# A change to a kernel

A Trainium2 kernel in raw Bass. Each change is traced through the code before it is run; then its result is given, and at the end why.

## The inputs

From the reference program:

~~~python
D_MODEL = 1024
BATCH = 1
SEQ = 512
DEPTH = 2
CHUNK = 64
N_MIXERS = 3
Q_BLOCK = 128
EPS = 1e-6
ROPE_THETA = 10000.0
NEG = -1e30
H_A = 16
DH_A = 64
H_IDX = 8
D_IDX = 64
D_IDX_ROPE = 32
TOPK_MAX = 256
T5_BUCKETS = 32
T5_MAX_DIST = 128
A_IN = 3 * H_A * DH_A + H_IDX * D_IDX + D_IDX + H_IDX
H_B = 16
Q_LORA = 256
KV_LORA = 128
QK_NOPE = 64
QK_ROPE = 32
V_DIM = 64
B_DOWN = Q_LORA + KV_LORA + QK_ROPE
H_C = 16
DH_C = 64
LEFT_CHUNKS = 8
REL_MAX_PAST = 128
REL_SPAN = REL_MAX_PAST + CHUNK
D_FF = 2816
CONV_W = 3
N_A = (DEPTH + 2) // N_MIXERS
N_B = (DEPTH + 1) // N_MIXERS
N_C = DEPTH // N_MIXERS
kernel_name = 'hybrid_chunk_causal_dsa_mla_band_convffn'
_drawn_inputs = setup_inputs
def setup_inputs(seed: int = 0) -> dict:
    key = jax.random.key(seed)
    ks = iter(jax.random.split(key, 32))
    f32 = jnp.float32
    def dense(shape, fan_in):
        return jax.random.normal(next(ks), shape, f32) * fan_in ** -0.5
    def gain(shape):
        return 1.0 + 0.05 * jax.random.normal(next(ks), shape, f32)
    def small(shape, s):
        return s * jax.random.normal(next(ks), shape, f32)
    return {
        'x': jax.random.normal(next(ks), (BATCH, SEQ, D_MODEL), f32),
        'norm_mix': gain((DEPTH, D_MODEL)),
        'norm_ffn': gain((DEPTH, D_MODEL)),
        't5_bias': small((T5_BUCKETS, H_A), 0.5),
        'a_w_in': dense((N_A, D_MODEL, A_IN), D_MODEL),
        'a_q_norm': gain((N_A, DH_A)),
        'a_k_norm': gain((N_A, DH_A)),
        'a_kidx_norm': gain((N_A, D_IDX)),
        'a_w_out': dense((N_A, H_A * DH_A, D_MODEL), H_A * DH_A),
        'b_w_down': dense((N_B, D_MODEL, B_DOWN), D_MODEL),
        'b_q_a_norm': gain((N_B, Q_LORA)),
        'b_kv_a_norm': gain((N_B, KV_LORA)),
        'b_w_uq': dense((N_B, Q_LORA, H_B * (QK_NOPE + QK_ROPE)), Q_LORA),
        'b_w_ukv': dense((N_B, KV_LORA, H_B * (QK_NOPE + V_DIM)), KV_LORA),
        'b_q_norm': gain((N_B, QK_NOPE + QK_ROPE)),
        'b_k_norm': gain((N_B, QK_NOPE + QK_ROPE)),
        'b_w_out': dense((N_B, H_B * V_DIM, D_MODEL), H_B * V_DIM),
        'c_w_in': dense((N_C, D_MODEL, 3 * H_C * DH_C), D_MODEL),
        'c_q_norm': gain((N_C, DH_C)),
        'c_k_norm': gain((N_C, DH_C)),
        'c_rel_bias': small((N_C, H_C, REL_SPAN), 0.5),
        'c_w_out': dense((N_C, H_C * DH_C, D_MODEL), H_C * DH_C),
        'f_w_up': dense((DEPTH, D_MODEL, 2 * D_FF), D_MODEL),
        'f_conv_w': dense((DEPTH, CONV_W, 2 * D_FF), CONV_W),
        'f_conv_b': small((DEPTH, 2 * D_FF), 0.01),
        'f_w_down': dense((DEPTH, D_FF, D_MODEL), D_FF),
    }
def setup_inputs(seed=0):
    import zlib
    import numpy as np
    out = dict(_drawn_inputs(seed))
    spreads = {}
    factors = {'a_q_norm': 5.39,
     'a_k_norm': 5.29,
     'b_q_a_norm': 8.0,
     'b_kv_a_norm': 5.328,
     'b_q_norm': 8.0,
     'b_k_norm': 8.0,
     'f_conv_b': 5.37}
    for name, (base, spread) in spreads.items():
        noise = np.random.default_rng([zlib.crc32(name.encode()), seed]).standard_normal(out[name].shape)
        drawn = base * np.exp(spread * noise) if base else spread * noise
        out[name] = __import__('jax').numpy.asarray(drawn.astype(out[name].dtype))
    for name, factor in factors.items():
        out[name] = (out[name] * factor).astype(out[name].dtype)
    return out
~~~

## The kernel

This version passes the check below. Parts that the changes do not touch are left out, as marked.

~~~python
from contextlib import ExitStack
import numpy as np
import concourse.bass as bass
from concourse import mybir
F32 = mybir.dt.float32
F32R = mybir.dt.float32r
BF16 = mybir.dt.bfloat16
ALU = mybir.AluOpType
ACT = mybir.ActivationFunctionType
AX = mybir.AxisListType.X
P = 128
S = 512
D = 1024
KD = D // P
T = S // P
CHUNK = 64
EPS = 1e-6
# ... lines 18 to 22 left out
H = 16
DH = 64
PAIRS = H // 2
H_IDX = 8
D_IDX = 64
ROT = 32
# ... lines 29 to 32 left out
A_SMALL = D_IDX + H_IDX
A_IN = A_KI + A_SMALL
Q_LORA = 256
KV_LORA = 128
B_DOWN = Q_LORA + KV_LORA + ROT
DB = DH + ROT
QW = H * DB
FF = 2816
FT = FF // P
CT = 2 * FT
UP_STEPS = FT // 2
SLOT = 2048
BLOCK_N = [128 * (b + 1) for b in range(T)]
ROW = sum(BLOCK_N)
UNITS = 3 * PAIRS
HALVES = 4 * T
Q_HALVES = 2 * T
# ... lines 50 to 55 stand in the diff
V_KIDX = 36 + 4 * 2 * CT
# ... lines 57 to 63 stand in the diff
G_COLS = 36
U_A = 0
U_AOUT = U_A + 16
U_UP = [U_AOUT + KD, 0]
U_DOWN = [U_UP[0] + 2 * UP_STEPS, 0]
U_B = U_DOWN[0] + FT
U_BOUT = U_B + 6
U_UP[1] = U_BOUT + KD
# ... lines 72 to 81 left out
ORDER = {0: tuple(range(KD)), 1: (4, 5, 6, 7, 0, 1, 2, 3), 2: (2, 3, 0, 1, 4, 5, 6, 7),
# ... lines 83 to 87 left out
def unit_words(u):
    if u < U_AOUT:
        return 4 * A_CHUNKS[(u - U_A) // 2][1]
    if u < U_UP[0]:
        return D
    if u < U_DOWN[0]:
        return SLOT
    if u < U_B:
        return D
    if u < U_BOUT:
        return (4 * B_DOWN, 4 * B_DOWN, QW, QW, D, D)[u - U_B]
    if u < U_UP[1]:
        return D
    return SLOT if u < U_DOWN[1] else D
# ... lines 102 to 114 left out
class Chain:
    def __init__(self, eng, sem):
        self.eng, self.sem, self.count = eng, sem, 0
    def then_wait(self, ins):
        self.count += 1
        ins.then_inc(self.sem, 1)
        self.eng.wait_ge(self.sem, self.count)
def hybrid_layers_kernel(nc, xt, vectors, t5_bias, a_in_wide, a_in_small, a_w_out, b_w_down, b_w_uq,
# ... lines 123 to 125 left out
    with ExitStack() as ctx:
        def sb(name, shape, dt=F32, scope=ctx):
            return scope.enter_context(nc.sbuf_tensor(name, shape, dt))
        def sem(name):
            return ctx.enter_context(nc.semaphore(name))
        xT = sb("xT", [P, KD, S])
        raw = sb("raw", [P, 2, SLOT])
# ... lines 133 to 144 stand in the diff
        gain = vec[:, 0:G_COLS]
        conv = vec[:, G_COLS:G_COLS + 4 * 2 * CT].rearrange("p (j c) -> p j c", j=4)
        g_kidx = vec[:, V_KIDX:V_KIDX + D_IDX]
        g_bq = vec[:, V_KIDX + D_IDX:V_KIDX + D_IDX + ROT]
        g_bk = vec[:, V_KIDX + D_IDX + ROT:V_LAT]
        g_lat = vec[:, V_LAT:V_COLS]
        ident = con[:, 0:P]
        cos = con[:, P:P + T * HALF].rearrange("p (t f) -> p t f", t=T)
        sin = con[:, P + T * HALF:C_COLS].rearrange("p (t f) -> p t f", t=T)
        ones = sb("ones", [P, P])
        eps = sb("eps", [P, 1])
        warm = sb("warm", [P, 1])
        q_scale = sb("q_scale", [P, 2])
        std = sb("std", [P, T])
        rstd = sb("rstd", [P, T])
# ... lines 160 to 163 left out
        hr = sb("hr", [P, 2, H])
        hf = sb("hf", [P, 2, H])
# ... lines 166 to 172 stand in the diff
        sb("pad_level", [P, 112])
        with ExitStack() as scope:
            h_hi = sb("h_hi", [P, KD, S], F32R, scope)
            h_lo = sb("h_lo", [P, KD, S], F32R, scope)
# ... lines 177 to 184 stand in the diff
        sb("pad_h0", [P, S])
        probs2 = sb("probs2", [P, 2, S])
# ... lines 187 to 190 left out
        with ExitStack() as scope:
            qT = sb("qT", [P, 16, S], F32, scope)
# ... lines 193 to 199 left out
        ps = ctx.enter_context(nc.psum_tensor("ps", [P, 8, 512], F32))
        qi_tok = [act[:, 0:4], act[:, 4:8]]
        qiT, kiT = act[:, 16:20], act[:, 20]
        ki_tok = qT[:, 8:9, :].rearrange("p a (t n) -> p (a t) n", t=T)
        score = act[:, 21:24].rearrange("p a n -> p (a n)")
        a_tmp = qT[:, 9:16].rearrange("p a n -> p (a n)")
        work = a_tmp[:, 0:1152]
        mask = sb("mask", [P, ROW], BF16)
# ... lines 208 to 214 stand in the diff
        ki_feat = a_sq[0:A_SMALL, :]
        ki_raw = act[:, 21, 0:T * A_SMALL].rearrange("p (t n) -> p t n", t=T)
        qi_tmp = a_tmp[:, 3264:3520].rearrange("p (j n) -> p j n", j=2)
        bucket = v[0:32, 0, 0:640]
# ... lines 219 to 226 stand in the diff
        w_hi_upper, w_lo_upper = sem("w_hi_upper"), sem("w_lo_upper")
        w_hi_done = sem("w_hi_done")
        w_lo_done = sem("w_lo_done")
# ... lines 230 to 244 left out
        ss_ok = sem("ss_ok")
        std_ok, rstd_ok = sem("std_ok"), sem("rstd_ok")
# ... lines 247 to 284 left out
        f_t2 = [sem(f"f_t2{n}") for n in range(2)]
        f_t1 = [sem(f"f_t1{n}") for n in range(2)]
# ... lines 287 to 304 stand in the diff
        m_tp = sem("m_tp")
        v_ev = sem("v_ev")
# ... lines 307 to 314 left out
        def _(sp):
            def load(u, src, dst=None, k=None):
                s = u % 2 if k is None else k
                if not isinstance(u, int) or u >= 2:
                    sp.wait_ge(w_lo_done, u - 1)
                sp.dma_start(dst if dst is not None else raw[:, s, :], src).then_inc(w_raw[s], 16)
# ... lines 321 to 328 left out
            sp.wait_ge(w_lo_done, U_A + 1)
# ... lines 330 to 384 left out
        def _(pool):
# ... lines 386 to 392 left out
            def rotate(lead, x1, x2, c, s, done):
# ... lines 394 to 401 left out
                ins = pool.tensor_tensor(x2, x2, t2, ALU.add)
# ... lines 403 to 409 left out
            def sum_squares(n):
                for k in range(1, KD):
# ... lines 412 to 414 left out
                    total = sq[:, ORDER[n][0], :]
                    pool.tensor_tensor(total, total, sq[:, ORDER[n][k], :], ALU.add).then_inc(sq_sum, 1)
# ... lines 417 to 422 left out
            def normed(n, u):
                slot = u % 4
                for e in range(2):
                    if e == 0:
                        pool.wait_ge(r_ok[n], u + 1)
                    for p, (b, at, w) in enumerate(U_PARTS[u % 3]):
                        x = probs[slot][:, e, at:at + w]
                        ins = pool.tensor_scalar(x, x, inv_sum[:, slot, e, p:p + 1], 1.0, ALU.mult, ALU.mult)
                    ins.then_inc(p_ok[n], 1)
            for j, g in enumerate((g_bq, g_bk)):
                for a in range(2):
                    own = g[:, a * HALF:(a + 1) * HALF].unsqueeze(1).to_broadcast([P, T, HALF])
                    other = g[:, (1 - a) * HALF:(2 - a) * HALF].unsqueeze(1).to_broadcast([P, T, HALF])
                    pool.tensor_tensor(rope[:, 2 * j, :, a * HALF:(a + 1) * HALF], cos, own, ALU.mult)
                    chain.then_wait(pool.tensor_tensor(rope[:, 2 * j + 1, :, a * HALF:(a + 1) * HALF], sin, other,
# ... lines 438 to 450 stand in the diff
            sum_squares(2)
            def turned(x, j, t, done):
                n = x.shape[1]
                t1, t2 = (rope_tmp[:, a, 0:n * ROT].rearrange("p (h d) -> p h d", d=ROT) for a in range(2))
                by_cos, by_sin = (rope[:, 2 * j + a, t, :].unsqueeze(1).to_broadcast([P, n, ROT]) for a in range(2))
                pool.tensor_tensor(t1, x, by_cos, ALU.mult)
                chain.then_wait(pool.tensor_tensor(
# ... lines 458 to 474 stand in the diff
        @block.scalar
        def _(sc):
            chain = Chain(sc, act_seq)
            def hi(u, free=None, n=None, k=None):
                s = u % 2 if k is None else k
                n = unit_words(u) if n is None else n
                sc.wait_ge(w_raw[s], 8 * (u - s) + 16)
                if free is not None:
                    sc.wait_ge(*free)
                sc.activation(w_hi[:, s, 0:n], raw[:, s, 0:n], ACT.Copy).then_inc(w_hi_done, 1)
            def features_hi(n, k, gain_at):
                if n == 0:
                    sc.wait_ge(x_in[k // 2], 16)
                else:
                    sc.wait_ge(x_new[n], ORDER[n].index(k) + 1)
                sc.activation(h_hi[:, k, :], xT[:, k, :], ACT.Identity,
                              scale=gain[:, gain_at + k:gain_at + k + 1]).then_inc(hi_ok[n], 1)
            def square_of(n, k):
                sc.activation(sq[:, k, :], xT[:, k, :], ACT.Square).then_inc(sq_ok, 1)
            def table(function):
                chain.then_wait(sc.activation(warm[:], eps[:], function))
# ... lines 496 to 502 stand in the diff
                features_hi(0, k, G_MIX)
                if k < 2:
                    hi(k)
            sc.wait_ge(rows_mm, 1)
            sc.activation(bias_sb[:, 0:512], ps[0:H, 5, :], ACT.Copy).then_inc(rows_sb, 1)
            sc.activation(bias_sb[:, 512:640], ps[0:H, 6, 0:128], ACT.Copy).then_inc(rows_sb, 1)
            for k in range(KD):
                square_of(0, k)
                if k == 1:
                    sc.wait_ge(w_first, 16)
                    sc.wait_ge(pa_half, 1)
                    sc.activation(w_hi[:, 0, 0:D], raw[:, 0, 0:D], ACT.Copy).then_inc(w_first_hi, 1)
                if k == 2:
                    sc.wait_ge(w_raw[0], 32)
                    sc.activation(w_hi[:, 0, D:SLOT], raw[:, 0, D:SLOT], ACT.Copy).then_inc(w_hi_done, 1)
                if k == 4:
                    sc.wait_ge(ki_mm, 1)
                    sc.activation(ki_feat, ps[0:A_SMALL, 7, :], ACT.Copy).then_inc(ki_out, 1)
            hi(3, (ki_mm, 1))
# ... lines 522 to 527 stand in the diff
                nonlocal sqn
# ... lines 529 to 531 left out
                sc.activation(a_sq[:, 0:n], ps[:, t, 0:n], ACT.Square,
                              scale=rstd[:, t:t + 1]).then_inc(pa_sq, 1)
                sqn += 1
                sc.wait_ge(pa_ss, sqn)
                sc.activation(hr[:, 0, 0:8], hs[:, 0, 0:8], ACT.Sqrt, bias=eps[:, 0:1],
                              scale=1.0 / DH).then_inc(pa_root, 1)
            def turned_out(kind, half, t):
# ... lines 539 to 541 left out
                bank = ps[:, 4 + t, :].rearrange("p (h n) -> p h n", n=P)
                cols = slice(t * P, (t + 1) * P)
                if kind == "qi":
                    sc.activation(qiT[:, :, cols], bank, ACT.Copy).then_inc(tp_out, 1)
                elif kind == "ki":
                    sc.activation(kiT, ps[:, 4, :], ACT.Copy).then_inc(tp_out, 1)
                elif kind == "q":
                    sc.activation(qT[:, 4 * half:4 * half + 4, cols], bank, ACT.Identity,
                                  scale=q_scale[:, 0:1]).then_inc(tp_out, 1)
# ... lines 551 to 553 left out
            def exps(n, u, e):
                slot = u % 4
                sc.wait_ge(l_ok[n], 2 * u + e + 1)
                for p, (b, at, w) in enumerate(U_PARTS[u % 3]):
                    x = probs[slot][:, e, at:at + w]
                    ins = sc.activation(x, x, ACT.Exp, bias=neg_max[:, slot, e, p:p + 1], scale=-1.0,
                                        accum_out=sums[:, slot, e, p:p + 1])
# ... lines 561 to 640 left out
            def onto_residual(n, u0, tiles, n_next, gain_at, nxt):
# ... lines 642 to 645 left out
                if n_next < 4:
                    half = unit_words(nxt) // 2
                    sc.wait_ge(w_raw[0], 8 * nxt + 16)
                    sc.activation(w_hi[:, 0, D:D + half], raw[:, 0, D:D + half], ACT.Copy).then_inc(w_hi_upper, 1)
                    order = ORDER[n_next]
                    for j, k in enumerate(order):
# ... lines 652 to 654 left out
                        if j == KD - 2:
                            hi(nxt, (r_done[n], KD), half)
                    for k in order[-2:]:
                        square_of(n_next, k)
# ... lines 659 to 665 stand in the diff
                def tap2(i, q, first):
# ... lines 667 to 670 left out
                    sc.activation(cv[:, q, :], u_in[:, q, 2:2 + S], ACT.Identity,
                                  bias=conv[:, 3, bass.ds(ch, 1)], scale=conv[:, 2, bass.ds(ch, 1)])\
                        .then_inc(f_t2[l], 1)
                def step(i, first=False, last=False):
                    if first:
                        hi(U_UP[l] + 2, (f_done[l], 2))
                        sc.wait_ge(bc_ok, l + 1)
                        sc.activation(rbc[:], ps[:, 1, :], ACT.Copy).then_inc(rbc_ok, 1)
# ... lines 679 to 693 left out
                    if last:
                        hi(U_DOWN[l] + 1, (f_done[l], 4 * i + 4))
                    else:
                        hi(U_UP[l] + 2 * i + 3, (f_done[l], 4 * i + 4), SLOT, 1)
# ... lines 698 to 701 left out
            attention(0)
# ... lines 703 to 730 stand in the diff
            def raw_tails(w):
                sc.wait_ge(m_mm, w + 1)
                if w >= 2:
                    sc.wait_ge(m_tok, w - 1)
                sc.activation(tails[:, w % 2].rearrange("p (c h) d -> p c h d", c=2), both_banks(w, DH, DB), ACT.Copy)\
                    .then_inc(m_tail, 1)
            def head_squares(w):
                n = DB if w < Q_HALVES else DH
                sc.wait_ge(m_mm, w + 1)
                if w:
                    sc.wait_ge(m_red, w)
                sc.activation(b_sq[:, 0:HH * n].rearrange("p (c h d) -> p c h d", c=2, d=n), both_banks(w, 0, n),
                              ACT.Square).then_inc(m_sq, 1)
# ... lines 744 to 757 stand in the diff
                t, half = (w // 2) % T, w % 2
                sc.wait_ge(m_tp, w + 1)
                for c in (2 * half,) if half else (0, 1):
                    bank = ps[0:DB, 4 + c, :].rearrange("p (h n) -> p h n", n=P)
                    if w < Q_HALVES:
                        sc.activation(qT[0:DB, 4 * c:4 * c + 4, t * P:(t + 1) * P], bank, ACT.Identity,
                                      scale=q_scale[0:DB, 1:2]).then_inc(h_ev_act, 1)
                    else:
# ... lines 766 to 789 stand in the diff
            attention(1)
            onto_residual(2, U_BOUT, KD, 3, G_FFN + KD, U_UP[1])
# ... lines 792 to 794 left out
        def _(dve):
            chain = Chain(dve, dve_seq)
            def lo(u, n=None, k=None):
                if isinstance(u, int):
                    if POOL_LO[0] <= u < POOL_LO[1]:
                        return
                    if u == POOL_LO[1]:
                        dve.wait_ge(w_lo_done, u)
                s = u % 2 if k is None else k
                n = unit_words(u) if n is None else n
                dve.wait_ge(w_hi_done, u + 1)
                dve.tensor_tensor(w_lo[:, s, 0:n], raw[:, s, 0:n], w_hi[:, s, 0:n].bitcast(F32), ALU.subtract)\
                    .then_inc(w_lo_done, 1)
            def prepare_lo(n, k, gain_at):
                dve.wait_ge(hi_ok[n], ORDER[n].index(k) + 1)
# ... lines 810 to 812 left out
            def token_rstd(n):
                dve.wait_ge(std_ok, n + 1)
                dve.reciprocal(rstd[:], std[:]).then_inc(rstd_ok, 1)
                dve.wait_ge(rstd_ok, n + 1)
# ... lines 817 to 955 left out
            def attention(n):
                for s in range(UNITS):
# ... lines 958 to 966 left out
                    if n == 1 and s == UNITS - 4:
                        dve.wait_ge(w_lo_done, U_BOUT)
# ... lines 969 to 972 left out
            def onto_residual(n, u0, tiles, n_next, gain_at, nxt):
# ... lines 974 to 978 left out
                if n_next < 4:
                    half = unit_words(nxt) // 2
                    dve.wait_ge(w_hi_upper, n + 1)
                    dve.tensor_tensor(w_lo[:, 0, D:D + half], raw[:, 0, D:D + half],
                                      w_hi[:, 0, D:D + half].bitcast(F32), ALU.subtract).then_inc(w_lo_upper, 1)
                for j, k in enumerate(order):
                    dve.wait_ge(r_done[n], j + 1)
                    dve.tensor_tensor(xT[:, k, :], xT[:, k, :], ps[:, k, :], ALU.add).then_inc(x_new[n_next], 1)
                    if n_next < 4 and j:
                        prepare_lo(n_next, order[j - 1], gain_at)
                if n_next < 4:
                    lo(nxt, half)
# ... lines 991 to 997 stand in the diff
                for t in range(T):
                    dve.tensor_scalar(diag[:, t, :], ident, rstd[:, t:t + 1], None, ALU.mult)\
                        .then_inc(diag_ok, 1)
                lo(U_UP[l] + 2)
                chain.then_wait(dve.memset(u_in[:, :, 0:2], 0.0))
                dve.wait_ge(rbc_ok, l + 1)
                def scaled(i, q, first):
# ... lines 1005 to 1007 left out
                    dve.tensor_tensor(u_in[:, q, 2:2 + S], ps[:, 4 + q, :], rbc[:], ALU.mult).then_inc(f_in[l], 1)
                def taps(i, qs):
                    for q in qs:
                        ch = l * CT + (q // 2) * FT + 2 * i + q % 2
                        dve.wait_ge(f_t2[l], 4 * i + q + 1)
                        dve.scalar_tensor_tensor(cv[:, q, :], u_in[:, q, 1:1 + S], conv[:, 1, bass.ds(ch, 1)],
                                                 cv[:, q, :], ALU.mult, ALU.add).then_inc(f_t1[l], 1)
                    for q in qs:
                        ch = l * CT + (q // 2) * FT + 2 * i + q % 2
                        dve.wait_ge(f_t1[l], 4 * i + q + 1)
                        dve.scalar_tensor_tensor(cv[:, q, :], u_in[:, q, 0:S], conv[:, 0, bass.ds(ch, 1)],
                                                 cv[:, q, :], ALU.mult, ALU.add).then_inc(f_t0[l], 1)
                def ffn_step(i, first=False, last=False):
# ... lines 1021 to 1041 left out
                    else:
                        lo(U_UP[l] + 2 * i + 3, SLOT, 1)
# ... lines 1044 to 1046 left out
                ffn_step(UP_STEPS - 1, last=True)
            attention(0)
# ... lines 1049 to 1083 stand in the diff
                dve.tensor_reduce(hs[:, w % 2, 0:HH], b_sq[:, 0:HH * n].rearrange("p (h d) -> p h d", d=n), AX, ALU.add)\
                    .then_inc(m_red, 1)
            def turned_heads(w):
                t = (w // 2) % T
                dve.wait_ge(m_tp, w + 1)
                bank = ps[0:DB, 7, :].rearrange("p (h n) -> p h n", n=P)
                if w < Q_HALVES:
                    dve.tensor_scalar(qT[0:DB, 12:16, t * P:(t + 1) * P], bank, q_scale[0:DB, 1:2], None, ALU.mult)\
                        .then_inc(h_ev_dve, 1)
                else:
                    dve.tensor_copy(act[0:DB, 20:24, t * P:(t + 1) * P], bank).then_inc(h_ev_dve, 1)
            def normed_heads(w):
                g, half = w // 2, w % 2
                n = 4 * (DB if w < Q_HALVES else 2 * DH)
                dve.wait_ge(m_root, w + 1)
                chain.then_wait(dve.reciprocal(hf[:, w % 2, 0:HH], hr[:, w % 2, 0:HH]))
                if w >= 4:
                    dve.wait_ge(m_tp, w - 3)
                tok = tok96[:, g % 2, half * HH * DB:(half + 1) * HH * DB]
                dve.tensor_tensor(tok.rearrange("p (c h d) -> p c h d", c=2, d=DB)[:, :, :, 0:DH],
                                  ps[:, 2 * half:2 * half + 2, 0:n].rearrange("p c (h d) -> p c h d", h=4)[:, :, :, 0:DH],
                                  hf[:, w % 2, 0:HH].rearrange("p (c h) -> p c h", c=2).unsqueeze(3)
                                  .to_broadcast([P, 2, 4, DH]), ALU.mult).then_inc(m_nope, 1)
                if w < Q_HALVES:
                    dve.wait_ge(m_rot, w + 1)
                    source = tails[:, w % 2]
# ... lines 1110 to 1126 stand in the diff
                    normed_heads(w)
            dve.wait_ge(corner_ok, 1)
# ... lines 1129 to 1133 left out
            onto_residual(2, U_BOUT, KD, 3, G_FFN + KD, U_UP[1])
            feed_forward(1)
            onto_residual(3, U_DOWN[1], FT, 4, 0, U_END)
# ... lines 1137 to 1148 stand in the diff
            pe.matmul(ps[0:H, 5, :], t5, bucket[:, 0:512], start=True, stop=True)
            pe.matmul(ps[0:H, 6, 0:128], t5, bucket[:, 512:640], start=True, stop=True).then_inc(rows_mm, 1)
            for k in range(KD):
                if k % 4 == 0:
                    pe.wait_ge(w_lo_done, k // 4 + 1)
                pe.wait_ge(lo_ok[0], k + 1)
                cols = slice((k % 4) * A_SMALL, (k % 4 + 1) * A_SMALL)
# ... lines 1156 to 1160 left out
            def scores(n, u):
# ... lines 1162 to 1164 left out
                if n == 0:
# ... lines 1166 to 1170 left out
                    for b, at, w in U_PARTS[j]:
                        for e in range(2):
                            part, rows = slice(e * DH, (e + 1) * DH), slice(b * P, (b + 1) * P)
# ... lines 1174 to 1201 left out
            for c, (c0, n, kind) in list(enumerate(A_CHUNKS))[1:]:
                for s in range(2):
# ... lines 1204 to 1216 left out
                    for t in range(T):
# ... lines 1218 to 1237 left out
                        if c == 1 and s == 0 and t == 0:
                            pe.wait_ge(ki_out, 1)
                            pe.wait_ge(c_in, 16 * 2)
                            for j in range(T):
# ... lines 1242 to 1247 stand in the diff
                        if c == 7 and s == 0 and t == T - 1:
                            pe.wait_ge(tp_out, 5 * T + 1 - QI_FROM)
# ... lines 1250 to 1254 left out
                        if c == 2 and s == 0:
# ... lines 1256 to 1258 left out
                            pe.wait_ge(std_ok, 1)
# ... lines 1260 to 1356 left out
            def feed_forward(l):
                n = 2 * l + 1
                def channels(i, q, first):
# ... lines 1360 to 1364 left out
                    for k in range(KD):
                        cols = slice(k * 2 * P + part * P, k * 2 * P + (part + 1) * P)
# ... lines 1367 to 1370 left out
                for j, k in enumerate(ORDER[n]):
# ... lines 1372 to 1374 left out
                    for q in range(2):
                        cols = slice((2 * k + q) * P, (2 * k + q + 1) * P)
# ... lines 1377 to 1394 left out
            def down(j, t):
                k = ORDER[2][j]
                at = (D * (k // 2) + B_DOWN * (k % 2)) if k < 4 else B_DOWN * (k - 4)
# ... lines 1398 to 1411 stand in the diff
                    if t == 0:
                        pe.wait_ge(lo_ok[2], k + 1)
                    ins = down(k, t)
# ... lines 1415 to 1430 stand in the diff
                    pe.wait_ge(m_nope, w - 1)
                    if w - 2 < Q_HALVES:
                        pe.wait_ge(m_tail, w - 1)
                    else:
                        pe.wait_ge(v_ev, w - 1 - Q_HALVES)
                if w < Q_HALVES:
                    for k in range(2):
                        if w == 0:
# ... lines 1439 to 1459 stand in the diff
                        pe.wait_ge(h_ev_dve, tiles_out_dve(w - 2))
                for h in range(half * HH, (half + 1) * HH):
# ... lines 1462 to 1474 stand in the diff
                    head_product(w)
                turn_heads(w - 2)
            pe.wait_ge(h_ev_act, tiles_out_act(HALVES - 1) - 1)
            pe.wait_ge(m_nope, HALVES)
            pe.wait_ge(v_ev, Q_HALVES)
            for u in range(2):
                scores(1, u)
            pe.wait_ge(h_ev_act, tiles_out_act(HALVES - 1))
            pe.wait_ge(h_ev_dve, tiles_out_dve(HALVES - 1))
# ... lines 1484 to 1488 left out
def product3(pe, dst, s_hi, s_lo, m_hi, m_lo, start, stop):
    pe.matmul(dst, s_hi, m_hi, start=start, stop=False)
    pe.matmul(dst, s_hi, m_lo, start=False, stop=False)
    return pe.matmul(dst, s_lo, m_hi, start=False, stop=stop)
# ... lines 1493 to 1545 left out
~~~

## The check

Each version is built for the chip and then run in the instruction-level simulator with its race detector on. The run must end, and the outputs must be finite and agree with the reference within bounds. A version can fail by a data race, a semaphore race, a deadlock, NaN or inf, wrong values, a read of memory that it has not written, or a refusal by the build. The simulator fills memory that was never written with NaN and refuses most reads of bytes that still belong to an earlier tile.

## Change 1, to the kernel above

~~~diff
--- before.py
+++ after.py
@@ -50,6 +50,7 @@
 HH = H // 2
 U_PARTS = (((1, 0, 256), (0, 256, 128)), ((2, 0, 384),), ((3, 0, 512),))
 U_COLS = (384, 384, 512)
+G_COL_AT = 96
 U_MASK = (0, 384, 768)
 MASK_AT = {1: 0, 0: 256, 2: 384, 3: 768}
 MIX_AT = (((1, 0), (1, 1), (0, 0)), ((2, 0), (2, 1), (2, 2)), ((3, 0), (3, 1), (3, 2), (3, 3)))
@@ -57,7 +58,8 @@
 V_LAT = V_KIDX + D_IDX + 2 * ROT
 V_COLS = V_LAT + Q_LORA + KV_LORA
 C_COLS = P + 2 * T * HALF
-SUMS_BANK = (4, 0, 4, 0)
+SUMS_BANK = (4, 0, 7, 0)
+SUMS_AT = (0, 0, 3 * P, 0)
 AHEAD = 5
 G_MIX, G_FFN = 0, 16
 G_AQ, G_AK, G_BQ, G_BK = 32, 33, 34, 35
@@ -133,12 +135,10 @@
         w_hi = sb("w_hi", [P, 2, SLOT], F32R)
         w_lo = sb("w_lo", [P, 2, SLOT], F32R)
         with ExitStack() as scope:
-            sb("pad_act", [P, 5, S], F32, scope)
-            ckv_hi = sb("ckv_hi", [P, S], F32R, scope)
-            ckv_lo = sb("ckv_lo", [P, S], F32R, scope)
-            sb("pad_act7", [P, S], F32, scope)
-            cq_hi = sb("cq_hi", [P, 2, S], F32R, scope)
-            cq_lo = sb("cq_lo", [P, 2, S], F32R, scope)
+            sb("pad_act", [P, 6, S], F32, scope)
+            c_pair = sb("c_pair", [P, 3, 2, S], F32R, scope)
+            uq_hi = sb("uq_hi", [P, 2, QW], F32R, scope)
+            uq_lo = sb("uq_lo", [P, 2, QW], F32R, scope)
         act = sb("act", [P, 24, S])
         vec = sb("vec", [P, V_COLS])
         con = sb("con", [P, C_COLS])
@@ -166,7 +166,6 @@
         small = sb("small", [P, T, 8])
         wi = sb("wi", [P, T, H_IDX])
         best8 = sb("best8", [P, 8])
-        kr_ss = sb("kr_ss", [P, T])
         v = sb("v", [P, T, D])
         sq = v[:].rearrange("p t (a n) -> p (t a) n", n=S)
         rope_tmp = sb("rope_tmp", [P, 2, H * HALF])
@@ -177,8 +176,6 @@
         with ExitStack() as scope:
             tok96 = sb("tok96", [P, 2, QW], F32, scope)
             b_sq = sb("b_sq", [P, QW // 2], F32, scope)
-            kv_hi = [sb(f"kv_hi{j}", [P, D], F32R, scope) for j in range(2)]
-            kv_lo = [sb(f"kv_lo{j}", [P, D], F32R, scope) for j in range(2)]
         probs0, probs1 = sb("probs0", [P, 2, S]), sb("probs1", [P, 2, S])
         probs3 = sb("probs3", [P, 2, S])
         toep_b1 = sb("toep_b1", [P, S])
@@ -208,7 +205,8 @@
         ident16 = sb("ident16", [P, P], BF16)
         corner = sb("corner", [P, S])
         rope = sb("rope", [P, 4, T, ROT])
-        kr_bias = sb("kr_bias", [P, T])
+        g_col = sb("g_col", [P, 4])
+        stat = sb("stat", [P, 12, T])
         relu = [a_tmp[:, 1152 + 512 * j:1664 + 512 * j] for j in range(3)]
         a_sq = a_tmp[:, 2688:3200]
         ki_sq = a_tmp[:, 3200:3264]
@@ -219,8 +217,12 @@
         t5 = v[0:32, 1, 0:H]
         bias_sb = act[0:H, 22:24].rearrange("p a n -> p (a n)")[:, 0:640]
         lat = act[:, 0:4, 0:B_DOWN]
-        b_scr = act[:, 4, 0:Q_LORA]
-        tails = act[:, 7, :].rearrange("p (j h d) -> p j h d", j=2, d=ROT)
+        lat_sq = qT[:, 12:16, :].rearrange("p a n -> p (a n)")[:, 0:T * B_DOWN].rearrange("p (t n) -> p t n", t=T)
+        tails = act[:, 5, :].rearrange("p (j h d) -> p j h d", j=2, d=ROT)
+        c_lo, c_hi = c_pair[:, :, 0, :], c_pair[:, :, 1, :]
+        LAT_AT = (Q_LORA, 0, P)
+        sum_q, sum_kv, sum_kr, m_tok2, m_inv, part, q_bias, s_sq, k_bias, s_kv, s_inv, kr_by = \
+            (stat[:, j, :] for j in range(12))
         SC_AT = {1: 0, 2: 256, 3: 640}
         w_raw = [sem("w_raw0"), sem("w_raw1")]
         w_first, w_first_hi, w_first_lo = sem("w_first"), sem("w_first_hi"), sem("w_first_lo")
@@ -287,18 +289,19 @@
         f_t0 = [sem(f"f_t0{n}") for n in range(2)]
         f_silu = [sem(f"f_silu{n}") for n in range(2)]
         f_act = [sem(f"f_act{n}") for n in range(2)]
-        pb_half, pb_done = sem("pb_half"), sem("pb_done")
+        pb_done = sem("pb_done")
         pb_raw = sem("pb_raw")
-        pb_root = sem("pb_root")
-        pb_lat = sem("pb_lat")
+        pb_sq = sem("pb_sq")
         pb_krot = sem("pb_krot")
         pb_cT, pb_chi, pb_clo = sem("pb_cT"), sem("pb_chi"), sem("pb_clo")
+        kv_scaled = sem("kv_scaled")
+        q_bias_ok, k_bias_ok = sem("q_bias_ok"), sem("k_bias_ok")
+        s_kv_ok, s_inv_ok = sem("s_kv_ok"), sem("s_inv_ok")
         m_mm = sem("m_mm")
         m_tail = sem("m_tail")
         m_sq = sem("m_sq")
         m_red = sem("m_red")
         m_root = sem("m_root")
-        kr_ok = sem("kr_ok")
         m_rot = sem("m_rot")
         m_nope = sem("m_nope")
         m_tok = sem("m_tok")
@@ -438,13 +441,14 @@
                                                        ALU.mult))
                 minus = rope[:, 2 * j + 1, :, 0:HALF]
                 chain.then_wait(pool.tensor_scalar(minus, minus, -1.0, None, ALU.mult))
-            def pool_lo(u, to, upper):
+            def pool_lo(u):
+                k, n = u % 2, unit_words(u)
                 pool.wait_ge(w_hi_done, u + 1)
                 pool.wait_ge(w_lo_done, u)
-                pool.tensor_tensor(to, raw[:, u % 2, 0:unit_words(u)], upper.bitcast(F32), ALU.subtract)\
+                pool.tensor_tensor(w_lo[:, k, 0:n], raw[:, k, 0:n], w_hi[:, k, 0:n].bitcast(F32), ALU.subtract)\
                     .then_inc(w_lo_done, 1)
             for u in range(POOL_LO[0], POOL_LO[1]):
-                pool_lo(u, w_lo[:, u % 2, :], w_hi[:, u % 2, :])
+                pool_lo(u)
             for u in range(UNITS):
                 normed(0, u)
             sum_squares(1)
@@ -458,17 +462,21 @@
                     t2.rearrange("p h (a f) -> p h a f", a=2), x.rearrange("p h (a f) -> p h a f", a=2)[:, :, ::-1, :],
                     by_sin.rearrange("p h (a f) -> p h a f", a=2), ALU.mult))
                 pool.tensor_tensor(x, t1, t2, ALU.add).then_inc(done, 1)
+            for k in range(2):
+                pool.wait_ge(w_raw[k], 8 * (U_B + 4) + 16)
+                pool.tensor_scalar(raw[:, k, 0:D], raw[:, k, 0:D], g_col[:, 0:1], 1.0, ALU.mult, ALU.mult)\
+                    .then_inc(kv_scaled, 1)
             for w in range(Q_HALVES):
                 pool.wait_ge(m_tail, w + 1)
                 turned(tails[:, w % 2], 0, w // 2, m_rot)
                 pool.wait_ge(m_rot, w + 1)
                 if w % 2:
                     t = w // 2
-                    pool.wait_ge(pb_root, 2 * (t + 1))
+                    pool.wait_ge(pb_sq, t // 2 + 1)
                     turned(lat[:, t, Q_LORA + KV_LORA:B_DOWN].unsqueeze(1), 1, t, pb_krot)
                     pool.wait_ge(pb_krot, t + 1)
                 if w in (2, 4):
-                    pool_lo(U_B + 3 + w // 2, kv_lo[w // 2 - 1][:], kv_hi[w // 2 - 1][:])
+                    pool_lo(U_B + 3 + w // 2)
             for u in range(UNITS):
                 normed(1, u)
             sum_squares(3)
@@ -496,7 +504,7 @@
             def root_of_mean(n):
                 sc.wait_ge(zeroed, 2)
                 sc.wait_ge(ss_ok, n + 1)
-                sc.activation(std[:], ps[:, SUMS_BANK[n], 0:T], ACT.Sqrt, bias=eps[:, 0:1], scale=1.0 / D)\
+                sc.activation(std[:], ps[:, SUMS_BANK[n], SUMS_AT[n]:SUMS_AT[n] + T], ACT.Sqrt, bias=eps[:, 0:1], scale=1.0 / D)\
                     .then_inc(std_ok, 1)
             sc.wait_ge(v_in, 16)
             for k in range(KD):
@@ -522,6 +530,7 @@
             sc.wait_ge(ki_mm, 2)
             sc.activation(ki_raw, ps[:, 7, :].rearrange("p (t n) -> p t n", t=T)[:, :, 0:A_SMALL],
                           ACT.Copy).then_inc(ki_out, 1)
+            chain.then_wait(sc.activation(g_col[:, 0:3], ps[:, 7, G_COL_AT:G_COL_AT + 3], ACT.Copy))
             sqn = 0
             tpn = 0
             def square(t, n, c):
@@ -659,7 +668,10 @@
                     hi(nxt + 1, (r_done[n], KD))
                     if nxt == U_B:
                         table(ACT.Sqrt)
-                        hi(U_B + 2, (pb_half, 1))
+                        for k in range(2):
+                            sc.wait_ge(w_raw[k], 8 * (U_B + 2) + 16)
+                            sc.activation(uq_hi[:, k, :], raw[:, k, 0:QW], ACT.Identity, scale=g_col[:, 1 + k:2 + k])\
+                                .then_inc(w_hi_done, 1)
                     root_of_mean(n_next)
             def feed_forward(l):
                 n = 2 * l + 1
@@ -703,28 +715,19 @@
             onto_residual(0, U_AOUT, KD, 1, G_FFN, U_UP[0])
             feed_forward(0)
             onto_residual(1, U_DOWN[0], FT, 2, G_MIX + KD, U_B)
-            def latent_roots(t):
-                sc.wait_ge(pb_raw, t + 1)
-                for j, (at, w) in enumerate(((0, Q_LORA), (Q_LORA, KV_LORA), (Q_LORA + KV_LORA, ROT))):
-                    total = kr_ss[:, t:t + 1] if j == 2 else small[:, t, j:j + 1]
-                    chain.then_wait(sc.activation(b_scr[:, 0:w], lat[:, t, at:at + w], ACT.Square,
-                                                  accum_out=total))
-                sc.activation(small[:, t, 2:3], small[:, t, 0:1], ACT.Sqrt, bias=eps[:, 0:1],
-                              scale=1.0 / Q_LORA).then_inc(pb_root, 1)
-                sc.activation(small[:, t, 3:4], small[:, t, 1:2], ACT.Sqrt, bias=eps[:, 0:1],
-                              scale=1.0 / KV_LORA).then_inc(pb_root, 1)
             def latents_hi(t):
                 sc.wait_ge(pb_cT, t + 1)
-                bank, cols = ps[:, 4 + t, 0:3 * P].rearrange("p (j n) -> p j n", n=P), slice(t * P, (t + 1) * P)
-                sc.activation(cq_hi[:, :, cols], bank[:, 0:2, :], ACT.Copy).then_inc(pb_chi, 1)
-                sc.activation(ckv_hi[:, cols], bank[:, 2, :], ACT.Copy).then_inc(pb_chi, 1)
-            latent_roots(0)
-            latent_roots(1)
+                sc.activation(c_hi[:, :, t * P:(t + 1) * P], ps[:, 4 + t, 0:3 * P].rearrange("p (j n) -> p j n", n=P),
+                              ACT.Copy).then_inc(pb_chi, 1)
+            def latent_squares(pair):
+                sc.wait_ge(pb_raw, 2 * pair + 2)
+                sc.activation(lat_sq[:, 2 * pair:2 * pair + 2, :], lat[:, 2 * pair:2 * pair + 2, :], ACT.Square)\
+                    .then_inc(pb_sq, 1)
             latents_hi(0)
-            hi(U_B + 3, (pb_done, T))
-            latent_roots(2)
+            latent_squares(0)
             latents_hi(1)
-            latent_roots(3)
+            latents_hi(2)
+            latent_squares(1)
             def both_banks(w, c0, c1):
                 n = 4 * (DB if w < Q_HALVES else 2 * DH)
                 return ps[:, 2 * (w % 2):2 * (w % 2) + 2, 0:n].rearrange("p c (h d) -> p c h d", h=4)[:, :, :, c0:c1]
@@ -744,14 +747,16 @@
             def values(w):
                 t = (w - Q_HALVES) // 2
                 sc.activation(v[:, t, (w % 2) * 512:(w % 2 + 1) * 512].rearrange("p (c h d) -> p c h d", c=2, d=DH),
-                              both_banks(w, DH, 2 * DH), ACT.Copy).then_inc(v_ev, 1)
+                              both_banks(w, DH, 2 * DH), ACT.Identity, scale=s_inv[:, t:t + 1]).then_inc(v_ev, 1)
             def head_roots(w):
+                t = (w // 2) % T
                 sc.wait_ge(m_red, w + 1)
-                if w >= Q_HALVES:
-                    sc.wait_ge(kr_ok, 1)
-                    bias = kr_bias[:, w // 2 - T:w // 2 - T + 1]
+                if w < Q_HALVES:
+                    sc.wait_ge(q_bias_ok, t // 2 + 1)
+                    bias = q_bias[:, t:t + 1]
                 else:
-                    bias = eps[:, 0:1]
+                    sc.wait_ge(k_bias_ok, 1)
+                    bias = k_bias[:, t:t + 1]
                 sc.activation(hr[:, w % 2, 0:HH], hs[:, w % 2, 0:HH], ACT.Sqrt, bias=bias, scale=1.0 / DB)\
                     .then_inc(m_root, 1)
             def turned_heads(w):
@@ -766,24 +771,29 @@
                         sc.activation(act[0:DB, 8 + 4 * c:12 + 4 * c, t * P:(t + 1) * P], bank, ACT.Copy)\
                             .then_inc(h_ev_act, 1)
             for w in range(HALVES + 2):
-                if w in (3, 5):
-                    sc.wait_ge(w_raw[w // 4], 8 * (U_B + 4) + 16)
-                    sc.activation(kv_hi[w // 4][:], raw[:, w // 4, 0:D], ACT.Copy).then_inc(w_hi_done, 1)
+                if w in (2, 4):
+                    sc.wait_ge(kv_scaled, w // 2)
+                    hi(U_B + 3 + w // 2, (pb_done, T))
+                if w == 6:
+                    sc.wait_ge(k_bias_ok, 1)
+                    sc.activation(s_kv, s_sq, ACT.Sqrt).then_inc(s_kv_ok, 1)
                 if w < Q_HALVES:
                     raw_tails(w)
                 if w < HALVES:
                     head_squares(w)
                 if Q_HALVES <= w < HALVES:
+                    if w == Q_HALVES:
+                        sc.wait_ge(s_inv_ok, 2)
                     values(w)
-                if w < 2:
-                    latents_hi(2 + w)
+                if w == 0:
+                    latents_hi(3)
                 if w >= 2:
                     turned_heads(w - 2)
                 if w < HALVES:
                     head_roots(w)
                 if w == HALVES - 1:
                     table(ACT.Exp)
-            hi(U_BOUT)
+            hi(U_BOUT, (m_mm, HALVES))
             for u in range(2):
                 for e in range(2):
                     exps(1, u, e)
@@ -991,7 +1001,7 @@
                     prepare_lo(n_next, order[KD - 1], gain_at)
                     lo(nxt + 1)
                     if nxt == U_B:
-                        lo(U_B + 2)
+                        return
                     token_rstd(n_next)
             def feed_forward(l):
                 n = 2 * l + 1
@@ -1049,35 +1059,46 @@
             onto_residual(0, U_AOUT, KD, 1, G_FFN, U_UP[0])
             feed_forward(0)
             onto_residual(1, U_DOWN[0], FT, 2, G_MIX + KD, U_B)
+            def upper_less(k):
+                dve.wait_ge(w_hi_done, U_B + 3 + k)
+                dve.scalar_tensor_tensor(uq_lo[:, k, :], raw[:, k, 0:QW], g_col[:, 1 + k:2 + k],
+                                         uq_hi[:, k, :].bitcast(F32), ALU.mult, ALU.subtract).then_inc(w_lo_done, 1)
             def latents_raw(t):
                 dve.wait_ge(pb_done, t + 1)
-                dve.tensor_scalar(lat[:, t, :], ps[:, t, 0:B_DOWN], rstd[:, t:t + 1], None, ALU.mult)\
-                    .then_inc(pb_raw, 1)
-            def latents_normed(t):
-                dve.wait_ge(pb_root, 2 * (t + 1))
-                dve.wait_ge(pb_raw, t + 1)
-                chain.then_wait(dve.reciprocal(small[:, t, 4:6], small[:, t, 2:4]))
-                for j, cols in enumerate((slice(0, Q_LORA), slice(Q_LORA, Q_LORA + KV_LORA))):
-                    dve.scalar_tensor_tensor(lat[:, t, cols], lat[:, t, cols], small[:, t, 4 + j:5 + j],
-                                             g_lat[:, cols], ALU.mult, ALU.mult).then_inc(pb_lat, 1)
+                dve.tensor_copy(lat[:, t, :], ps[:, t, 0:B_DOWN]).then_inc(pb_raw, 1)
             def latents_lo(t):
-                bank, cols = ps[:, 4 + t, 0:3 * P].rearrange("p (j n) -> p j n", n=P), slice(t * P, (t + 1) * P)
-                dve.wait_ge(pb_chi, 2 * t + 2)
-                dve.tensor_tensor(cq_lo[:, :, cols], bank[:, 0:2, :], cq_hi[:, :, cols].bitcast(F32),
-                                  ALU.subtract).then_inc(pb_clo, 1)
-                dve.tensor_tensor(ckv_lo[:, cols], bank[:, 2, :], ckv_hi[:, cols].bitcast(F32),
-                                  ALU.subtract).then_inc(pb_clo, 1)
+                cols = slice(t * P, (t + 1) * P)
+                dve.wait_ge(pb_chi, t + 1)
+                dve.tensor_tensor(c_lo[:, :, cols], ps[:, 4 + t, 0:3 * P].rearrange("p (j n) -> p j n", n=P),
+                                  c_hi[:, :, cols].bitcast(F32), ALU.subtract).then_inc(pb_clo, 1)
+            def q_biases(pair):
+                ts = slice(2 * pair, 2 * pair + 2)
+                dve.wait_ge(pb_sq, pair + 1)
+                chain.then_wait(dve.tensor_reduce(sum_q[:, ts], lat_sq[:, ts, 0:Q_LORA], AX, ALU.add))
+                chain.then_wait(dve.tensor_scalar(part[:, ts], sum_q[:, ts], EPS / Q_LORA, None, ALU.mult))
+                dve.scalar_tensor_tensor(q_bias[:, ts], m_tok2[:, ts], EPS * EPS, part[:, ts], ALU.mult, ALU.add)\
+                    .then_inc(q_bias_ok, 1)
+            def k_biases():
+                dve.tensor_reduce(sum_kv, lat_sq[:, :, Q_LORA:Q_LORA + KV_LORA], AX, ALU.add)
+                chain.then_wait(dve.tensor_reduce(sum_kr, lat_sq[:, :, Q_LORA + KV_LORA:B_DOWN], AX, ALU.add))
+                dve.tensor_scalar(sum_kv, sum_kv, 1.0 / KV_LORA, None, ALU.mult)
+                chain.then_wait(dve.tensor_tensor(sum_kr, sum_kr, m_inv, ALU.mult))
+                dve.scalar_tensor_tensor(s_sq, m_tok2, EPS, sum_kv, ALU.mult, ALU.add)
+                chain.then_wait(dve.tensor_scalar(sum_kr, sum_kr, 1.0 / DB, EPS, ALU.mult, ALU.add))
+                dve.tensor_tensor(k_bias, sum_kr, s_sq, ALU.mult).then_inc(k_bias_ok, 1)
+            upper_less(0)
+            upper_less(1)
             latents_raw(0)
             latents_raw(1)
-            latents_normed(0)
+            token_rstd(2)
+            dve.tensor_tensor(m_tok2, std[:], std[:], ALU.mult)
+            chain.then_wait(dve.tensor_tensor(m_inv, rstd[:], rstd[:], ALU.mult))
+            latents_lo(0)
             latents_raw(2)
+            latents_lo(1)
+            q_biases(0)
             latents_raw(3)
-            latents_lo(0)
-            latents_normed(1)
-            lo(U_B + 3)
-            latents_normed(2)
-            latents_lo(1)
-            latents_normed(3)
+            latents_lo(2)
             def head_sums(w):
                 n = DB if w < Q_HALVES else DH
                 dve.wait_ge(m_sq, w + 1)
@@ -1110,17 +1131,25 @@
                 else:
                     dve.wait_ge(pb_krot, g - T + 1)
                     source = lat[:, g - T, Q_LORA + KV_LORA:B_DOWN].unsqueeze(1).to_broadcast([P, HH, ROT])
-                dve.tensor_tensor(tok.rearrange("p (h d) -> p h d", d=DB)[:, :, DH:DB], source,
-                                  hf[:, w % 2, 0:HH].unsqueeze(2).to_broadcast([P, HH, ROT]), ALU.mult)\
-                    .then_inc(m_tok, 1)
+                by = 1.0 if w < Q_HALVES else kr_by[:, g - T:g - T + 1]
+                dve.scalar_tensor_tensor(tok.rearrange("p (h d) -> p h d", d=DB)[:, :, DH:DB], source, by,
+                                         hf[:, w % 2, 0:HH].unsqueeze(2).to_broadcast([P, HH, ROT]),
+                                         ALU.mult, ALU.mult).then_inc(m_tok, 1)
             for w in range(HALVES + 2):
                 if w < HALVES:
                     head_sums(w)
-                if w < 2:
-                    latents_lo(2 + w)
+                if w == 0:
+                    latents_lo(3)
+                if w == 1:
+                    q_biases(1)
                 if w == 2:
-                    dve.wait_ge(pb_root, 2 * T)
-                    dve.tensor_scalar(kr_bias[:], kr_ss[:], 1.0 / DB, EPS, ALU.mult, ALU.add).then_inc(kr_ok, 1)
+                    k_biases()
+                if w == Q_HALVES - 1:
+                    dve.wait_ge(s_kv_ok, 1)
+                    dve.reciprocal(s_inv, s_kv).then_inc(s_inv_ok, 1)
+                    dve.tensor_tensor(kr_by, s_kv, rstd[:], ALU.mult).then_inc(s_inv_ok, 1)
+                if w == Q_HALVES:
+                    dve.wait_ge(s_inv_ok, 2)
                 if w >= 2 and w % 2:
                     turned_heads(w - 2)
                 if w < HALVES:
@@ -1137,12 +1166,12 @@
         @block.tensor
         def _(pe):
             def token_sums(n):
-                bank = SUMS_BANK[n]
+                bank, at = SUMS_BANK[n], SUMS_AT[n]
                 pe.wait_ge(zeroed, 2)
                 pe.wait_ge(sq_sum, (KD - 1) * (n + 1))
                 pe.wait_ge(lo_ok[n], KD)
                 for t in range(T):
-                    ins = pe.matmul(ps[:, bank, t:t + 1], sq[:, ORDER[n][0], t * P:(t + 1) * P], ones[:, 0:1],
+                    ins = pe.matmul(ps[:, bank, at + t:at + t + 1], sq[:, ORDER[n][0], t * P:(t + 1) * P], ones[:, 0:1],
                                     start=True, stop=True)
                 ins.then_inc(ss_ok, 1)
             pe.wait_ge(b_in, 16 * 2)
@@ -1242,6 +1271,9 @@
                                 ins = pe.transpose(ps[:, 7, j * P:j * P + A_SMALL],
                                                    a_sq[0:A_SMALL, j * P:(j + 1) * P],
                                                    ident[0:A_SMALL, 0:A_SMALL])
+                            for j, at in enumerate(LAT_AT):
+                                ins = pe.matmul(ps[:, 7, G_COL_AT + j:G_COL_AT + j + 1], g_lat[:, at:at + P],
+                                                ident[:, 0:1], start=True, stop=True)
                             ins.then_inc(ki_mm, 1)
                         if c == 1 and s == 1 and t == T - 2:
                             token_sums(0)
@@ -1398,14 +1430,18 @@
                 cols, tok = slice(at, at + B_DOWN), slice(t * P, (t + 1) * P)
                 return product3(pe, ps[:, t, 0:B_DOWN], h_hi[:, k, tok], h_lo[:, k, tok],
                                 w_hi[:, k // 4, cols], w_lo[:, k // 4, cols], j == 0, j == KD - 1)
+            def turn_latents(t):
+                pe.wait_ge(pb_raw, t + 1)
+                for j, at in enumerate(LAT_AT):
+                    ins = pe.transpose(ps[:, 4 + t, j * P:(j + 1) * P], lat[:, t, at:at + P], ident)
+                ins.then_inc(pb_cT, 1)
             pe.wait_ge(w_lo_upper, 2)
             for j in range(4):
                 if j == 2:
                     pe.wait_ge(w_lo_done, U_B + 1)
                 for t in (2, 3, 0, 1):
                     pe.wait_ge(lo_ok[2], max(j + 1, ORDER[2].index(t)))
-                    ins = down(j, t)
-            ins.then_inc(pb_half, 1)
+                    down(j, t)
             pe.wait_ge(w_lo_done, U_B + 2)
             for t in range(T):
                 for k in range(4, KD):
@@ -1415,16 +1451,12 @@
                 ins.then_inc(pb_done, 1)
                 if t == 1:
                     token_sums(2)
-            pe.wait_ge(std_ok, 3)
-            def turn_latents(t):
-                pe.wait_ge(pb_lat, 2 * (t + 1))
-                for j in range(3):
-                    ins = pe.transpose(ps[:, 4 + t, j * P:(j + 1) * P], lat[:, t, j * P:(j + 1) * P], ident)
-                ins.then_inc(pb_cT, 1)
+                if t in (1, 2):
+                    turn_latents(t - 1)
             def head_product(w):
                 g, half = w // 2, w % 2
                 tok = slice((g % T) * P, (g % T + 1) * P)
-                pe.wait_ge(pb_clo, 2 * (g % T + 1))
+                pe.wait_ge(pb_clo, g % T + 1)
                 if w < 2:
                     pe.wait_ge(pb_raw, 2 * half + 2)
                 else:
@@ -1439,21 +1471,21 @@
                             pe.wait_ge(w_lo_done, U_B + 3 + k)
                         for c in (2 * half, 2 * half + 1):
                             cols = slice(c * 384, (c + 1) * 384)
-                            ins = product3(pe, ps[:, c, 0:384], cq_hi[:, k, tok], cq_lo[:, k, tok],
-                                           w_hi[:, k, cols], w_lo[:, k, cols], k == 0, k == 1)
+                            ins = product3(pe, ps[:, c, 0:384], c_hi[:, 1 + k, tok], c_lo[:, 1 + k, tok],
+                                           uq_hi[:, k, cols], uq_lo[:, k, cols], k == 0, k == 1)
                 else:
                     if g == T:
                         pe.wait_ge(w_lo_done, U_B + 5 + half)
                     for c in range(2):
                         cols = slice(c * 512, (c + 1) * 512)
-                        ins = product3(pe, ps[:, 2 * half + c, :], ckv_hi[:, tok], ckv_lo[:, tok],
-                                       kv_hi[half][:, cols], kv_lo[half][:, cols], True, True)
+                        ins = product3(pe, ps[:, 2 * half + c, :], c_hi[:, 0, tok], c_lo[:, 0, tok],
+                                       w_hi[:, half, cols], w_lo[:, half, cols], True, True)
                 ins.then_inc(m_mm, 1)
             def turn_heads(w):
                 g, half = w // 2, w % 2
                 pe.wait_ge(m_tok, w + 1)
                 if w < 2:
-                    pe.wait_ge(pb_clo, 4 * half + 4)
+                    pe.wait_ge(pb_clo, 2 * half + 2)
                 else:
                     pe.wait_ge(h_ev_act, tiles_out_act(w - 2))
                     if half:
@@ -1462,13 +1494,12 @@
                     ins = pe.transpose(ps[0:DB, 4 + h // 4, (h % 4) * P:(h % 4 + 1) * P],
                                        tok96[:, g % 2, h * DB:(h + 1) * DB], ident)
                 ins.then_inc(m_tp, 1)
-            turn_latents(0)
+            turn_latents(2)
             head_product(0)
-            turn_latents(1)
+            pe.wait_ge(std_ok, 3)
+            turn_latents(3)
             head_product(1)
-            turn_latents(2)
             head_product(2)
-            turn_latents(3)
             turn_heads(0)
             for w in range(3, HALVES + 2):
                 if w < HALVES:
~~~

### Trace

1. The hunks in order:
   - `SUMS_BANK[2]` moves from bank 4 to bank 7, at column 384.
   - The act overlay becomes `pad_act` 6, `c_pair` 6, `uq_hi` 6 and `uq_lo` 6 slots.
   - `kr_ss`, `kr_bias` and `kv_hi/lo` go. `g_col`, `stat`, `lat_sq` (in `qT[:,12:16]`) and `tails` in act slot 5 arrive.
   - Semaphores `pb_half`, `pb_root`, `pb_lat` and `kr_ok` go, and six new ones arrive.
   - Pool scales raw by the kv gain, and `pool_lo` uses `w_lo`.
   - ACT fills `g_col` from bank 7, writes `uq_hi`, squares latents, and moves the kv `hi` to w = 2, 4.
   - DVE gets `upper_less`, raw latents, `q_biases`, `k_biases`, `s_inv` and `kr_by`.
   - PE gets gain-column matmuls and earlier `turn_latents`.

2. Overlay sizes. `uq_hi` is 2·1536 = 3072 words, or 6 slots of 512, so 6+6+6+6 = 24, exactly `act`. `c_pair` j=0 (kv) sits in slots 6 and 7, j=1 in 8 and 9, j=2 in 10 and 11; uq fills 12 to 23. K heads are evicted into act 8..23 from w = 8. Could that overwrite q operands? The eviction waits `m_tp` 9, and `turn_heads(8)` is issued after `head_product(9)`. The Trainium skill (TensorE) states that MATMULs complete in program order, so products 0 to 7 are done. kv operands in slots 6 and 7 are never touched. Other growth is 44 words per partition, before padding.

3. Does `uq_hi` overwrite FFN activations in act 12..17? `hi(nxt + 1, (r_done[n], KD))` precedes it on ACT, so the down products have finished. `uq_lo` follows through `w_hi_done`.

4. Weight counters. U_B = 68. Units 70 and 71 need `w_raw` 8·70+16 = 576 in each slot: 36 loads of 16, right for both. Load 70 needs `w_lo_done` 69 and load 71 needs 70, both reached by `lo(U_B)` and `lo(nxt + 1)` before DVE returns. `uq_hi` lifts `w_hi_done` to 71 and 72; `upper_less(k)` waits 71+k and lifts `w_lo_done` to 71 and 72. Loads 72 and 73 follow. Pool waits 8·72+16 = 592, scales and increments `kv_scaled`; ACT waits 1, then 2. `pool_lo(72)` waits `w_hi_done` 73 and `w_lo_done` 72; `pool_lo(73)` waits 74 and 73. PE waits 73+half. The counts agree.

5. `w_hi` reuse: `hi(72,(pb_done,4))` waits for the last down product, and `pool_lo` follows it. `hi(U_BOUT,(m_mm,HALVES))` waits for every kv product reading `w_hi`/`w_lo`. The removed `pb_half` wait protected a `w_hi` write that no longer exists.

6. Gain columns. `g_lat[:, at:at+P]` as stationary against `ident[:,0:1]` gives row 0 of the replicated gain as a column. `LAT_AT` (256, 0, 128) gives kv, q0 and q1, matching `g_col` 0, 1, 2 and `c_pair` order. Columns 96..98 of bank 7 miss the transposes at 0..71 and 128..199. PE has `ki_out` and `c_in`, and ACT passed `v_in` before `ki_out`.

7. The ACT copy of `g_col` comes after the counted `ki_raw` copy. Could PE rewrite bank 7 while it reads? `chain.then_wait` holds ACT before later work. PE waits `std_ok` 1 at c == 2, and the bank 4+t transposes carry tokens scaled by rstd. Whether `root_of_mean(0)` stands after the copy, and the exact first bank 7 rewrite, are in omitted lines; no printed line shows an unordered rewrite.

8. Bank 7 for the sums: `token_sums(2)` writes 384..387 after `lo_ok[2]` reaches 8, so DVE's residual reads have ended. ACT reads it into `std`. PE waits `std_ok` 3 before `turn_latents(3)` writes bank 7. In between it uses banks 2 to 6 and 0, 1 only. Closed.

9. Startup cycle check. DVE: `latents_raw(0)`, `(1)` need `pb_done` 1, 2. PE's `turn_latents(0)` after t = 1 needs `pb_raw` 1. ACT takes the root after `ss_ok` 3, then `latents_hi(0)`, squares with `pb_raw` 2, and `latents_hi(1)`. DVE gets `std_ok`, then `pb_chi` 1, raw 2, `pb_chi` 2, `pb_sq` 1 and raw 3. PE `turn_latents(2)` needs `pb_raw` 3 and product 0 needs `pb_clo` 1, `pb_raw` 2; `turn_latents(3)` needs `pb_raw` 4, which does not depend on product 0. ACT at w = 0 then has `pb_cT` 4, and DVE `latents_lo(3)` follows. `head_product(2)` needs `m_nope` 1, reached once `q_bias_ok` 1 lets the root run. No cycle.

10. Middle and late trips. ACT w = 4 (t = 2) needs `q_bias_ok` 2, given at DVE w = 1. DVE w = 2 gives `k_bias_ok`; ACT w = 6 gives `s_kv_ok`; DVE w = 7 gives `s_inv_ok` 2; ACT w = 8 uses it in `values`, and DVE itself waits for 2 before `kr_by`. At w = 17 only `turn_heads(15)` remains. No cycle.

11. `lat_sq` uses 4·416 = 1664 of 2048 words. DVE's first write to `qT[12:16]` is `turned_heads(1)` at w = 3; `k_biases` finished reading at w = 2 with chain waits. ACT's `turned_heads` writes only slots 0..11 of `qT`. Pool rotates `lat[t]` only after `pb_sq` t//2+1, so squares come first.

12. DVE read-after-write: `m_tok2` and `sum_kv` are each followed by another DVE op whose completion is awaited. ScalarE and VectorE queues are strict FIFO in the Trainium skill (PSUM), and its VectorE page says that one intervening DVE op removes the stale read. Pool's `t1`/`t2` products use this form too.

13. Algebra, with r token rstd and m = 1/r². S = mean(y²)+eps·m; the q root needs eps·S = eps·sum/256 + eps²·m, as coded. For k, Skv = sum_kv/128+eps·m and the bias is (sum_kr·r²/96+eps)·Skv; nope is raw/root, rope has the extra r·sqrt(Skv), and v is raw/sqrt(Skv). All match. `uq_lo` subtracts `uq_hi` from the same scaled product.

14. Operands: Pool touches SBUF only, every DVE op has at most one PSUM tensor, and product operands are F32R pairs. `b_sq` and `tok96` total 3840 words, inside `h_hi`'s 4096, and are written after `m_mm`, past the last down product.

15. No fault is established. The riskiest new access is the uncounted `g_col` read of bank 7, closed as far as printed by its chain wait and PE's `std_ok` wait. The forecast is a pass.

Verdict before the run: it passes the check (chance of passing: 80 in 100).

### Result

The version passed the check. It also gave the right result on a Trainium2 chip.

## Why change 1 passed

A near version failed with a data race:

~~~text
PsumBankConflict: PSUM bank conflict (core 0): PE WRITE(ps) and the earlier Activation READ(ps) both use PSUM bank 4, partitions 0-31, and nothing orders them: the earlier instruction is Activation instruction #405 and engine PE is only synchronized with Activation instructions through #404.
Prior Instruction I-1514 : ACT Activation wait:S[ss_ok]>=3 out=[dt.float32@std_set:[[4, 128], [1, 4]]] in=[dt.float32@ps_set+2432:[[4096, 128], [1, 4]], dt.float32@eps_set:[[1, 128], [1, 1]], 0.0009765625, 0] func=ActivationFunctionType.Sqrt  update:S[std_ok]++1
[cut]
~~~

From that version to this one:

~~~diff
--- before.py
+++ after.py
@@ -59,5 +59,5 @@
 V_COLS = V_LAT + Q_LORA + KV_LORA
 C_COLS = P + 2 * T * HALF
-SUMS_BANK = (4, 0, 4, 0)
+SUMS_BANK = (4, 0, 7, 0)
 SUMS_AT = (0, 0, 3 * P, 0)
 AHEAD = 5
@@ -1487,5 +1487,4 @@
                 if w < 2:
                     pe.wait_ge(pb_clo, 2 * half + 2)
-                    pe.wait_ge(std_ok, 3)
                 else:
                     pe.wait_ge(h_ev_act, tiles_out_act(w - 2))
@@ -1498,4 +1497,5 @@
             turn_latents(2)
             head_product(0)
+            pe.wait_ge(std_ok, 3)
             turn_latents(3)
             head_product(1)
~~~

The change now turns the latents before the token root is known to be finished. In this version `token_sums(2)` writes bank 7, columns 384 to 387. ACT reads them in `root_of_mean(2)` and raises `std_ok` to 3. PE meanwhile writes only banks 2 and 3 (down products), 4, 5 and 6 (`turn_latents(0)` to `(2)`), and 0 and 1 (`head_product(0)`). Its next write to bank 7 is `turn_latents(3)`, behind `pe.wait_ge(std_ok, 3)`.

The near version had `SUMS_BANK = (4, 0, 4, 0)`. The message's read offset 2432 is 4·512 + 384, in bank 4. Its `wait:S[ss_ok]>=3` and `S[std_ok]++1` mark the third token root. The PE write is likely `turn_latents(0)`, to bank 4 columns 0 to 383 and gated only by `pb_raw`; the message does not print the PE instruction. The columns are disjoint, but the bank is the same. The `std_ok` wait stood in `turn_heads`, after those transposes, so PE was ordered only through ACT #404 while the read was #405.

The rule comes from the message and from the Trainium skill on PSUM: two engines on one bank and quadrant must be ordered, whatever the addresses. This version's chip result was right; the near version on a chip: not run.

The trace in hindsight. Step 8 decided it: it listed PE's banks between `token_sums(2)` and `turn_latents(3)` and closed the read of bank 7 with the `std_ok` wait. The near message confirms that this was the live risk, although step 15 ranked the `g_col` read above it. Recounted and sound: U_B = 68, `w_raw` 576 and 592, 24 act slots, 1664 of 2048 words for `lat_sq`, 3840 of 4096 for the `h_hi` overlay, and net growth of 44 words. Step 7 rested in part on left-out lines: the order of `root_of_mean(0)` after the `g_col` copy and the first rewrite of bank 7. The simulator pass settles that doubt for the checker, along with the cycle checks of steps 9 and 10.

To carry over. When a change lets PE start writing PSUM banks earlier than a wait it used to pass first, list every bank PE writes before the new place of that wait, and check that no other engine's pending read lies in one of them, even at disjoint columns.
